# A change to a kernel

A Trainium2 kernel in raw Bass. Each change is traced through the code before it is run; then its result is given, and at the end why.

## The inputs

From the reference program:

~~~python
D_MODEL = 2048
BATCH = 1
SEQ = 256
DEPTH = 1
HEAD_DIM = 128
GRID_W = 64
Q_BLOCK = 128
EPS = 1e-6
A_HEADS = D_MODEL // (2 * HEAD_DIM)
A_KV_HEADS = A_HEADS // 4
A_GROUP = A_HEADS // A_KV_HEADS
A_ROPE_THETA = 10000.0
AXIAL_DIM = HEAD_DIM // 2
B_VDIM = 2 * HEAD_DIM
B_HEADS = D_MODEL // (2 * B_VDIM)
PARTIAL_ROPE_DIM = HEAD_DIM // 4
PARTIAL_ROPE_THETA = 500000.0
A_Q = A_HEADS * HEAD_DIM
A_KV = A_KV_HEADS * HEAD_DIM
B_QK = B_HEADS * 2 * HEAD_DIM
B_V = B_HEADS * B_VDIM
D_IN = A_Q + 2 * A_KV + 2 * B_QK + B_V
D_MIX = A_Q + B_V
D_FF = 5632
DEPTH_2 = 2
CTX_LEN = 256
POOL_WIDTH = D_MODEL // 4
CONV_WIDTH = D_MODEL // 4
NA_WIDTH = D_MODEL - POOL_WIDTH - CONV_WIDTH
MIX_WIDTH = POOL_WIDTH + NA_WIDTH + CONV_WIDTH
POOL_WINDOWS = (2, 4, 8, 16)
POOL_GROUP = POOL_WIDTH // len(POOL_WINDOWS)
NA_HEAD_DIM = 64
NA_HEADS = NA_WIDTH // NA_HEAD_DIM
NA_KH = 8
NA_KW = 16
ROPE_THETA = 10000.0
CONV_K = 31
NORM_EPS = 1e-6
LN_EPS = 1e-5
OFF_A_V = 0
def setup_inputs(seed=0):
    out = dict(first_inputs(seed))
    for name, value in second_inputs(seed + 1).items():
        if name != "x":
            out[name + "_2"] = value
    return out
def setup_inputs(seed=0):
    import zlib
    import numpy as np
    out = dict(_drawn_inputs(seed))
    spreads = {}
    factors = {'ffn1_norm': 5.081,
     'mix_norm': 3.025,
     'a_q_norm': 8.0,
     'a_k_norm': 8.0,
     'b_q_norm': 4.934,
     'b_k_norm': 4.578,
     'b_subln': 5.887,
     'ffn2_norm': 8.0,
     'out_norm': 2.875,
     'ctx_2': 2.794,
     'b_mod_2': 8.0,
     'norm_g_2': 8.0,
     'pool_scale_2': 4.243,
     'na_rpb_2': 24.703,
     'conv_dw_b_2': 57.762,
     'conv_ln_g_2': 42.021,
     'conv_ln_b_2': 64.0,
     'conv_pw_b_2': 60.247,
     'final_norm_g_2': 21.201}
    for name, (base, spread) in spreads.items():
        noise = np.random.default_rng([zlib.crc32(name.encode()), seed]).standard_normal(out[name].shape)
        drawn = base * np.exp(spread * noise) if base else spread * noise
        out[name] = __import__('jax').numpy.asarray(drawn.astype(out[name].dtype))
    for name, factor in factors.items():
        out[name] = (out[name] * factor).astype(out[name].dtype)
    return out
~~~

## The kernel

This version passes the check below. Parts that the changes do not touch are left out, as marked.

~~~python
from contextlib import ExitStack
import numpy as np
import concourse.bass as bass
from concourse import mybir
F32 = mybir.dt.float32
F32R = mybir.dt.float32r
ACT = mybir.ActivationFunctionType
ALU = mybir.AluOpType
AX = mybir.AxisListType.X
P = 128
D = 2048
KT = D // P
# ... lines 13 to 19 left out
A_HEADS, B_HEADS = 8, 4
# ... lines 21 to 67 left out
def build(nc, a, out, xs_dram):
    ctx = ExitStack()
    with ctx:
        sem_names = """raw0 raw1 raw2 raw3 hi_made lo_made pieces_used acc_done acc_taken tp_done tg_full tg_hi
            tg_lo ss_made var_made sd_made const_in rows_in cols_made cols_taken gate_act dve_step
             x_in0 x_in1 x_in2 x_in3 sq_made oh_hi oh_lo rope_in roped qk_ss qk_sd cg_done cg_taken s_done m_ready p_made pn_made
            o_done o_taken lam_e ob_made x4_in xs_out ctx_in c_raw c_again modg0 modg1 modd0 modd1 mod_done silu_c
# ... lines 75 to 78 left out
        S = {n: ctx.enter_context(nc.semaphore(n)) for n in sem_names}
# ... lines 80 to 103 left out
        vd = at("vd", Q + 12 * K1, [P, 2, B_HEADS * L])
        qkT = at("qkT", Q + 36 * K1, [P, 26, L])
        ob = at("ob", Q + 62 * K1, [P, B_HEADS, 2, L])
# ... lines 107 to 172 left out
        obs = keep("obs", [P, 2 * B_HEADS])
# ... lines 174 to 210 left out
        phase("at1", 0, 0, B_HEADS)
# ... lines 212 to 319 left out
        def chunk_pieces(pe, src, nt, p0, kts, bank, free, after=None, before=None, apart=False, between=None):
# ... lines 321 to 404 left out
        def o_total(n):
            return B_HEADS + 8 * (3 if n > 0 else 0) + 8 * (2 if n > 1 else 0)
# ... lines 407 to 418 left out
        def _(sp):
# ... lines 420 to 459 left out
            for ly in range(2):
# ... lines 461 to 489 left out
                sp.wait_ge(S["o_taken"], o_total(ly + 1))
# ... lines 491 to 498 left out
        def _(act):
# ... lines 500 to 768 left out
                    if j in (12, 13):
                        t = j - 12
                        act.wait_ge(S["acc_taken"], phases["ca1"].taken)
                        square(sqj2[:, t], x4[:, 2 + t, 3 * CH:D], ssp[:, 2 + t, 3:4])
                    if j == 15:
                        z_root(2, 4)
                if 16 * c + j == 28:
                    z_take(zst2, 1, 1, 3)
                for n in ctx_kts(16 * c + j):
                    z_hi(phases["n41"], n, (1,))
            units = 0
            cgs = 12
            for ly in range(2):
                nt = NT[ly]
                z_side = (ca0_side, ca1_side)[ly]
                def ca_side(c, j, ly=ly, nt=nt, z_side=z_side):
                    z_side(c, j)
                    ph = phases[f"ca{ly}"]
                    if c in (2, 4) and 5 <= j < 5 + nt:
                        act.wait_ge(S["acc_taken"], ph.taken + c * nt)
                        t = j - 5
                        if c == 2:
                            act.activation(ca[:, 1, t], ca[:, 1, t], ACT.Sigmoid).then_inc(S["sig_made"], 1)
                        else:
                            act.activation(ca[:, 4, t], ca[:, 4, t], ACT.Silu).then_inc(S["ag_made"], 1)
                    if c == 3 and j in (2, 3, 8, 9):
                        k = (2, 3, 8, 9).index(j)
                        if k == 0:
                            act.wait_ge(S["pad_made"], 2 * (ly + 1))
                        act.wait_ge(S["yt_done"], 4 * ly + k + 1)
                        act.activation(yT[:, k, 0:nt // 2, PAD:PAD + L],
                                       tp[k % 2][:, 0:nt * P].rearrange("p (s n) -> p s n", n=L),
                                       ACT.Copy).then_inc(S["yt_taken"], 1)
                    if (c, j) in pool_places(ly)[1]:
                        g = pool_places(ly)[1].index((c, j))
                        act.wait_ge(S["pl_done"], 4 * ly + g + 1)
                        act.activation(pdT[:, g, 0:nt * P], cg[g % 2][:, 0:nt * P], ACT.Copy).then_inc(S["pl_taken"], 1)
                for n in range(LOOK):
                    z_side(0, n)
                stream(phases[f"ca{ly}"].pieces, 5, after=ca_side)
                def gate_c(c, j, ly=ly, nt=nt):
                    if c == 0 and 5 <= j < 5 + nt:
                        act.wait_ge(S["acc_taken"], phases[f"ca{ly}"].taken + 5 * nt)
                        act.activation(gC[:, j - 5], ca[:, 2, j - 5], ACT.Silu).then_inc(S["gc_made"], 1)
                for k, (nm_, _, n_, _) in enumerate(SEGS[ly]):
                    stream(phases[f"s{ly}{nm_}"].pieces, n_, after=gate_c if k == 0 else None)
                U = 6 if nt == 4 else 4
                u0, v0, kinds = units, units // 2, kinds_of(nt)
                act.wait_ge(S["acc_taken"], phases[f"mx{ly}"].taken)
                act.activation(qkvg[:, 3, 0:nt], qkvg[:, 3, 0:nt], ACT.Silu).then_inc(S["gates_made"], 1)
                act.wait_ge(S["z_made"], (5 if ly else 0) + 1)
                act.activation(sv[:, 0:nt], sv[:, 0:nt], ACT.Sqrt).then_inc(S["cf_sd"], 1)
                for t in range(nt):
                    k = (4 if ly else 0) + t
                    act.wait_ge(S["cz_done"], k + 1)
                    if t >= 2:
                        act.wait_ge(S["pw_done"], k - 1)
                    for c in range(4):
                        ins = act.activation(sT[:, t % 2, c * P:(c + 1) * P], cg[t % 2][:, c * P:(c + 1) * P], ACT.Silu,
                                             scale=cvec[:, 8 + 4 * ly + c:9 + 4 * ly + c],
                                             bias=cvec[:, 16 + 4 * ly + c:17 + 4 * ly + c])
                    ins.then_inc(S["s_made"], 1)
                def take_k(p):
                    act.wait_ge(S["cg_done"], cgs + 2 * p + 2)
                    act.activation(Tk[p % 2][:], cg[1][:], ACT.Copy).then_inc(S["cg_taken"], 1)
                def na_exp(u):
                    s = u % 4
                    act.wait_ge(S["m_ready"], 16 + u0 + u + 1)
                    if kinds[u % U][1] < 2:
                        act.activation(pr[:, s], pr[:, s], ACT.Exp, bias=nm4[:, s, 0:1], scale=-1.0,
                                       accum_out=sm4[:, s, 0:1]).then_inc(S["p_made"], 1)
                    else:
                        for t in range(2):
                            cols = slice(t * L, (t + 1) * L)
                            ins = act.activation(pr[:, s, cols], pr[:, s, cols], ACT.Exp, bias=nm4[:, s, t:t + 1], scale=-1.0,
                                                 accum_out=sm4[:, s, t:t + 1])
                        ins.then_inc(S["p_made"], 1)
                def na_pt(u):
                    act.wait_ge(S["pt_done"], u0 + u + 1)
                    act.wait_ge(S["o_done"], 12 + v0 + max(u // 2 - 1, 0))
# ... lines 849 to 862 stand in the diff
                    na_exp(u)
                na_pt(0)
                na_pt(1)
                if G == 2:
                    take_k(1)
                na_groups(step, nt)
                units += 8 * U
                cgs += 16
                def o_hi(n, ly=ly, nt=nt):
                    ph, dst = phases[f"mx{ly}"], hT[0][:, kt_of(n), 0:nt * P]
                    if n in O_TURNED:
                        k = O_TURNED.index(n)
                        act.wait_ge(S["tp_done"], ph.turns + k + 1)
                        act.activation(dst, o_bank(nt, k), ACT.Copy).then_inc(S["tg_hi"], 1)
                    else:
                        act.wait_ge(S["o_taken"], o_total(ly + 1))
                        act.activation(tok_tiles(dst), head_rows(nt, n), ACT.Copy).then_inc(S["tg_hi"], 1)
                def o2_side(c, j, ly=ly, nt=nt):
                    if c == 0 and j < 16:
                        o_hi(j)
                    for i in gate_at(nt, c, j - 6):
                        who, k = strip_of(nt, i)
                        act.wait_ge(S["gs_done"], 8 * ly + i + 1)
                        act.activation(gatb[:, who, k * CH:(k + 1) * CH], cg[i % 2][:], ACT.Copy).then_inc(S["gs_taken"], 1)
                    if c == 0:
                        return
                    for t in range(nt):
                        if j == 5 + 2 * (t // 2) + t % 2:
                            act.wait_ge(S["acc_taken"], phases[f"o2{ly}"].taken + nt * (c - 1) + t + 1)
                            square(sqj2[:, t % 2], x4[:, t, (c - 1) * CH:c * CH], ssp[:, t, c - 1:c])
                    if ly == 0 and j == 10:
                        z_take(zst2, 1, 0, c - 1)
                    if ly == 0 and j == 12:
                        z_take(zst2, 1, 1, c - 1)
                    if c == 3 and j == 14:
                        act.activation(zs[:, 5:6], ones[:, 0:1], ACT.Sqrt)
                    if ly == 0 and c == 3 and j == 15:
                        last_sums(ly, nt)
                        z_take(zst2, 1, 0, 3)
                def last_sums(ly, nt):
                    for t in range(2):
                        act.wait_ge(S["acc_taken"], phases[f"o2{ly}"].taken + 3 * nt + t + 1)
                        square(sqj2[:, t], x4[:, t, 3 * CH:D], ssp[:, t, 3:4])
                    z_root(0, 2)
                for n in range(LOOK):
                    o_hi(n)
                stream(phases[f"o2{ly}"].pieces, 4, last=ly == 1, after=o2_side)
                if ly:
                    last_sums(ly, nt)
            act.wait_ge(S["rs_made"], norms[0])
            act.wait_ge(S["w_made"], x_w[0] + 8)
            act.activation(x4[:, 0], x4[:, 0], ACT.Copy, scale=zs[:, 0:1]).then_inc(S["y_made"], 1)
            act.wait_ge(S["y_made"], 1)
            act.dma_start(out_v[:, 0], x4[:, 0]).then_inc(S["y_out"], 16)
            act.wait_ge(S["y_out"], 32)
        @block.vector
        def _(dve):
            link = Link(dve, S["dve_step"])
            norms = [0, 0]
            sums = [0]
            def group_lo(g, dst, dst_hi, src):
                dve.wait_ge(S["tg_hi"], g + 1)
                dve.tensor_tensor(dst, src, dst_hi, ALU.subtract).then_inc(S["tg_lo"], 1)
            def sum_squares(nt):
                sums[0] += 8
                dve.wait_ge(S["sq_made"], sums[0])
                link(dve.tensor_reduce(ss[:, 0:nt], ssp[:, 0:nt], AX, ALU.add))
                norms[0] += 1
                dve.tensor_scalar(rs[:, 0:nt], ss[:, 0:nt], 1.0 / D, EPS, ALU.mult, ALU.add).then_inc(S["var_made"], 1)
            def reciprocal_root(nt):
                dve.wait_ge(S["sd_made"], norms[0])
                dve.reciprocal(rs[:, 0:nt], sd[:, 0:nt]).then_inc(S["rs_made"], 1)
            def x_lo(ph, v, c):
                for f in range(2):
                    dve.wait_ge(S["tg_hi"], ph.groups + 2 * c + f + 1)
                    for k in range(2):
                        kt = 4 * c + 2 * f + k
                        ins = dve.scalar_tensor_tensor(out=h1[1][:, kt, :], in0=tp[f][:, k * L:(k + 1) * L],
                                                       scalar=vec[:, v * KT + kt:v * KT + kt + 1],
                                                       in1=h1[0][:, kt, :].bitcast(F32), op0=ALU.mult, op1=ALU.subtract)
# ... lines 943 to 1178 left out
            def diff_out(h):
                dve.wait_ge(S["o_done"], 9 + h)
                dve.tensor_copy(ob[:, h], tp[1][:].rearrange("p (t n) -> p t n", n=L)).then_inc(S["o_taken"], 1)
            def diff_squares(h):
                dve.wait_ge(S["o_taken"], h + 1)
# ... lines 1184 to 1375 left out
            for ly in range(2):
# ... lines 1377 to 1446 left out
                U = 6 if nt == 4 else 4
                u0, v0, kinds = units, units // 2, kinds_of(nt)
                dve.wait_ge(S["acc_taken"], phases[f"mx{ly}"].taken)
                cg0 = 12 + 16 * ly
                G = U // 2
# ... lines 1452 to 1475 left out
                def na_gate(g):
                    s, t = 2 * g % 4, kinds[2 * g % U][1]
                    n = 2 if t == 2 else 1
                    dve.wait_ge(S["p_made"], 16 + u0 + 2 * g + 2)
                    wait(dve, "gr_made", v0 + g - 1)
                    link(dve.reciprocal(rr4[:, s:s + 2, 0:n], sm4[:, s:s + 2, 0:n]))
                    for k in range(n):
                        gv = qkvg[:, 3, t + k, g // G * P:(g // G + 1) * P].rearrange("p (e d) -> p e d", d=NA_D)
                        ins = dve.tensor_tensor(gv, gv, rr4[:, s:s + 2, k:k + 1].broadcast_to([P, 2, NA_D]), ALU.mult)
                    ins.then_inc(S["gr_made"], 1)
                def na_out(g):
# ... lines 1487 to 1489 left out
                    block = qkvg[:, 3, t:t + n, g // G * P:(g // G + 1) * P]
                    dve.wait_ge(S["gt_done"], v0 + g + 1)
                    dve.tensor_copy(block, tok_tiles(acc[3][:, cols])).then_inc(S["gt_taken"], 1)
                    dve.wait_ge(S["o_done"], 12 + v0 + g + 1)
                    dve.wait_ge(S["gt_taken"], v0 + g + 1)
                    dve.tensor_tensor(block, tok_tiles(acc[2][:, cols]), block, ALU.mult).then_inc(S["o_taken"], 1)
                def step(g):
                    p = g // G
                    na_gate(g - 1)
                    if g % G == (G - 2) and p < 7:
                        take_q(p + 1)
                    for u in (2 * g + 2, 2 * g + 3):
                        if g + 1 < 8 * G:
# ... lines 1503 to 1534 left out
                if G == 2:
# ... lines 1536 to 1610 left out
        def _(pe):
# ... lines 1612 to 1798 left out
            def diff_values(h):
                pe.wait_ge(S["cg_taken"], 9 + h)
                pe.wait_ge(S["acc_taken"], phases["i1"].taken + (16 if h < 2 else 18))
                if h:
                    pe.wait_ge(S["o_taken"], h)
# ... lines 1804 to 1920 left out
            for ly in range(2):
# ... lines 1922 to 1955 left out
                            ins = pe.matmul(cg[t % 2][:, g * P:(g + 1) * P], pdT[:, g, t * P:(t + 1) * P], wpool[:, g, :],
                                            start=True, stop=True)
                        ins.then_inc(S["py_done"], 1)
                z_stream(phases[f"ca{ly}"], phases[f"n4{ly}"], nt, ca_side)
                pe.wait_ge(S["tg_lo"], phases[f"ca{ly}"].groups)
                before = nt
                for nm_, _, n_, snt in SEGS[ly]:
                    if snt == 2:
                        pair_stream(phases[f"s{ly}{nm_}"], hT_tile, n_, int(nm_ == "q"))
                    else:
                        stream(phases[f"s{ly}{nm_}"], hT_tile, n_, snt, before=before)
                    before = snt
                pe.wait_ge(S["py_taken"], 4 * ly + nt)
                fill(cg[0], 4)
                pe.wait_ge(S["conv_step"], 132 * (ly + 1))
                pe.wait_ge(S["yt_taken"], 4 * (ly + 1))
                for t in range(nt):
                    pe.wait_ge(S["acc_taken"], phases[f"mx{ly}"].taken - 4 + t + 1)
                    for c in range(4):
                        ins = pe.transpose(acc[t][:, c * P:(c + 1) * P], cv[:, c, t * P:(t + 1) * P], ident[:])
                    ins.then_inc(S["cf_done"], 1)
                def normed_turn(t):
                    pe.wait_ge(S["z_made"], (5 if ly else 0) + t + 2)
                    if t >= 2:
                        pe.wait_ge(S["s_made"], (4 if ly else 0) + t - 1)
                    for c in range(4):
                        ins = pe.transpose(cg[t % 2][:, c * P:(c + 1) * P], zb[:, t % 2, c * P:(c + 1) * P], ident[:])
                    ins.then_inc(S["cz_done"], 1)
                def pointwise(t):
                    k = (4 if ly else 0) + t
                    pe.wait_ge(S["s_made"], k + 1)
                    if t >= 2:
                        pe.wait_ge(S["yc_made"], k - 1)
                    for c in range(4):
                        ins = pe.matmul(tp[t % 2][:], sT[:, t % 2, c * P:(c + 1) * P], cpw[:, c, :], start=(c == 0),
                                        stop=(c == 3))
                    ins.then_inc(S["pw_done"], 1)
                U = 6 if nt == 4 else 4
                u0, v0, kinds = units, units // 2, kinds_of(nt)
                G = U // 2
                def staged(p):
                    pe.wait_ge(S["st_dve"], 8 * ly + p + 1)
                    pe.wait_ge(S["cg_taken"], cgs + 2 * p)
                    for m in range(2):
                        for k in range(nt if m == 0 else 4):
                            ins = pe.transpose(cg[m][:, k * P:(k + 1) * P], qkvg[:, m, k, p * P:(p + 1) * P], ident[:])
                        ins.then_inc(S["cg_done"], 1)
                def na_scores(g):
                    pair, t = g // G, kinds[2 * g % U][1]
                    if g % G == 0:
                        pe.wait_ge(S["cg_taken"], cgs + 2 * pair + 2)
                    pe.wait_ge(S["m_ready"], 16 + u0 + 2 * g)
                    q, kk = Tq[pair % 2], Tk[pair % 2]
                    for tt in range(1 if t < 2 else 2):
                        for e in range(2):
                            r = slice(e * NA_D, (e + 1) * NA_D)
                            if t < 2:
                                ins = pe.matmul(acc[e][:], q[r, t * P:(t + 1) * P], kk[r, :], start=True, stop=True)
                            else:
                                ins = pe.matmul(acc[e][:, tt * L:(tt + 1) * L], q[r, L + tt * P:L + (tt + 1) * P],
                                                kk[r, L:2 * L], start=True, stop=True)
                            if t < 2 or tt:
                                ins.then_inc(S["s_done"], 1)
                def na_turn(u):
                    pe.wait_ge(S["p_made"], 16 + u0 + u + 1)
                    pe.wait_ge(S["pt_taken"], max(u0 + u - 1, 0))
                    for j in range(4):
                        src = pr[:, u % 4, j * P:(j + 1) * P] if kinds[u % U][1] < 2 else \
                            pr[:, u % 4, (j % 2) * L + j // 2 * P:(j % 2) * L + j // 2 * P + P]
                        ins = pe.transpose(tp[u % 2][:, j * P:(j + 1) * P], src, ident[:])
                    ins.then_inc(S["pt_done"], 1)
                def na_gate(g):
                    t, c0 = kinds[2 * g % U][1], g % 2 * L
                    pe.wait_ge(S["gr_made"], v0 + g + 1)
                    pe.wait_ge(S["o_taken"], B_HEADS + v0 + max(g - 1, 0))
                    for k in range(2 if t == 2 else 1):
                        ins = pe.transpose(acc[3][:, c0 + k * P:c0 + (k + 1) * P],
                                           qkvg[:, 3, t + k, g // G * P:(g // G + 1) * P], ident[:])
                    ins.then_inc(S["gt_done"], 1)
                def na_values(g):
# ... lines 2036 to 2041 stand in the diff
                                            qkvg[:, 2, first + j, pair_cols(0, g // G, e * NA_D, NA_D)],
                                            pt[:, (2 * g + e) % 4, j * w:(j + 1) * w], start=(j == 0), stop=(j == n - 1))
                    ins.then_inc(S["o_done"], 1)
                def step(g):
                    p = g // G
                    if g % G == (G - 2) and p < 7:
# ... lines 2048 to 2058 stand in the diff
                    if t + 1 < nt:
                        normed_turn(t + 1)
                    if t == 0:
                        pe.wait_ge(S["cf_in"], 32 * (ly + 1))
                    if t == nt - 1:
                        pe.wait_ge(S["s_made"], (4 if ly else 0) + nt)
                        staged(0)
                    pointwise(t)
                na_scores(0)
                na_scores(1)
                pe.wait_ge(S["yc_made"], (4 if ly else 0) + nt)
                na_turn(0)
                na_turn(1)
                if G == 2:
                    staged(1)
                na_groups(step, nt)
                units += 8 * U
                cgs += 16
                pe.wait_ge(S["pt_taken"], units)
                ring = 8 // nt
                def o_turn(n, ly=ly, nt=nt, ring=ring):
                    ph, kt, k = phases[f"mx{ly}"], kt_of(n), O_TURNED.index(n)
                    if k >= ring:
                        pe.wait_ge(S["tg_lo"], ph.groups + O_TURNED[k - ring] + 1)
                    if k in (2, 3):
                        pe.wait_ge(S["o_taken"], o_total(ly + 1))
                    for t in range(nt):
                        src = ya[:, t, kt * P:(kt + 1) * P] if kt < 4 else gC[:, t, (kt - 12) * P:(kt - 11) * P]
                        ins = pe.transpose(o_bank(nt, k)[:, t * P:(t + 1) * P], src, ident[:])
                    ins.then_inc(S["tp_done"], 1)
                for n in range(ring):
                    o_turn(n)
                def o2_side(c, j, ly=ly, nt=nt, ring=ring, o_turn=o_turn):
                    if c == 0 and j + ring in O_TURNED:
                        o_turn(j + ring)
                    for i in gate_at(nt, c, j - 1):
                        pe.wait_ge(S["gate_diag"], 8 * ly + i + 1)
                        wait(pe, "gs_taken", 8 * ly + i - 1)
                        pe.matmul(cg[i % 2][:], ones[:], dg[:, i % 2], start=True, stop=True).then_inc(S["gs_done"], 1)
                    if ly == 0 and c and j in (8, 10):
                        t0 = j - 8
                        pe.wait_ge(S["acc_taken"], phases["o20"].taken + 4 * (c - 1) + t0 + 2)
                        z_turn(x4, t0, (c - 1) * CH)
                ph = phases[f"o2{ly}"]
                for c in range(4):
                    def free(t, c=c, ph=ph, nt=nt, ly=ly):
                        if c == 0:
                            pe.wait_ge(S["o_taken"], o_total(ly + 1))
                        elif nt == 4:
                            pe.wait_ge(S["acc_taken"], ph.taken + nt * (c - 1) + t + 1)
                        elif c > 1:
                            pe.wait_ge(S["acc_taken"], ph.taken + nt * (c - 2) + t + 1)
                    def x_ready(t):
                        if t == 2:
                            pe.wait_ge(S["acc_taken"], phases["ca1"].taken - 2)
                            z_turn(x4, 0, 3 * CH)
                    b = first_bank(nt, c)
                    chunk_pieces(pe, hT_tile, nt, ph.pieces + 16 * c, 16, acc[b:b + nt], free, lambda j, c=c: o2_side(c, j),
                                 (lambda j, ly=ly: pe.wait_ge(S["tg_lo"], phases[f"mx{ly}"].groups + j + 1))
                                 if c == 0 else None, c == 3, x_ready if c == 3 else None)
                if ly == 0:
                    pe.wait_ge(S["gs_taken"], 8)
                    rows_over(2, 0, 2)
                    fill(cg[1], 4)
        @block.gpsimd
        def _(pool):
            def gain_load(c):
                wait(pool, "w_made", 2 * c)
                pool.dma_start(ogc[:], row_bc(a["out_norm"][0:1, c * CH:(c + 1) * CH], CH)).then_inc(S["og_in"], 16)
            def ctx_load(c):
                if c == 0:
                    pool.wait_ge(S["tg_lo"], phases["d2"].groups)
                else:
                    pool.wait_ge(S["zt_taken"], 2 + 4 * (c - 1))
                    pool.wait_ge(S["sq_made"], 26 + 6 * (c - 1))
                pool.dma_start(cst[:], ctx_v[:, :, c * CH:(c + 1) * CH]).then_inc(S["ctx_in"], 16)
            gain_load(0)
            pool.wait_ge(S["x_in3"], 16)
            for n in range(6 * FC):
                mod_load(pool, n)
# ... lines 2139 to 2189 left out
    arrays.update(cosa=cosa, sina=sina, cosb=cosb, sinb=sinb, cosn=cosn, sinn=sinn, pmat=pool_matrices(),
                  ident=np.eye(P, dtype=np.float32))
# ... lines 2192 to 2198 left out
~~~

## The check

Each version is built for the chip and then run in the instruction-level simulator with its race detector on. The run must end, and the outputs must be finite and agree with the reference within bounds. A version can fail by a data race, a semaphore race, a deadlock, NaN or inf, wrong values, a read of memory that it has not written, or a refusal by the build. The simulator fills memory that was never written with NaN and refuses most reads of bytes that still belong to an earlier tile.

## Change 1, to the kernel above

~~~diff
--- before.py
+++ after.py
@@ -849,14 +849,14 @@
                     act.activation(pt[:, u % 4], tp[u % 2][:], ACT.Copy).then_inc(S["pt_taken"], 1)
                 def step(g):
                     p = g // G
+                    for u in (2 * g - 2, 2 * g - 1):
+                        if g > 1:
+                            na_pt(u)
                     if g % G == (G - 2) and p < 7:
                         take_k(p + 1)
                     for u in (2 * g + 2, 2 * g + 3):
                         if g + 1 < 8 * G:
                             na_exp(u)
-                    for u in (2 * g, 2 * g + 1):
-                        if g < 8 * G:
-                            na_pt(u)
                 G = U // 2
                 take_k(0)
                 for u in range(4):
@@ -2036,6 +2036,7 @@
                     t, c0 = kinds[2 * g % U][1], g % 2 * L
                     w, first, n = (P, 0, 4) if t < 2 else (L, 2, 2)
                     pe.wait_ge(S["pt_taken"], u0 + 2 * g + 2)
+                    pe.wait_ge(S["o_taken"], B_HEADS + v0 + g)
                     for j in range(n):
                         for e in range(2):
                             ins = pe.matmul(acc[2][e * NA_D:(e + 1) * NA_D, c0:c0 + w],
@@ -2048,11 +2049,11 @@
                         staged(p + 1)
                     if g + 1 < 8 * G:
                         na_scores(g + 1)
+                    na_values(g - 1)
+                    na_gate(g - 1)
                     for u in (2 * g, 2 * g + 1):
                         if g < 8 * G:
                             na_turn(u)
-                    na_gate(g - 1)
-                    na_values(g - 1)
                 fill(cg[0], 6)
                 normed_turn(0)
                 for t in range(nt):
~~~

### Trace

1. Hunks in order.
- ACT `step(g)`: the loop `for u in (2 * g, 2 * g + 1)` with `na_pt` goes. A loop over `2g-2, 2g-1` under `g > 1` is put first, ahead of `take_k` and `na_exp`. It touches `tp[u % 2]`, `pt[:, u % 4]`, `pt_taken`.
- PE `na_values(g)`: gains `pe.wait_ge(S["o_taken"], B_HEADS + v0 + g)`, guarding `acc[2]`.
- PE `step(g)`: `na_values(g - 1)`, then `na_gate(g - 1)`, now stand before the `na_turn` pair; formerly turns, gate, values. Touches `acc[2]`, `acc[3]`, `tp`, `o_done`, `gt_done`, `pt_done`.

2. Is every unit still turned out exactly once? `na_groups` is not printed. The calls `na_gate(g - 1)`, the guards `g < 8 * G` and the separate `take_k(1)` for G = 2 imply g = 1 .. 8G. Units 0 and 1 come from the explicit `na_pt(0)`, `na_pt(1)`. Step 1 takes none, step 2 takes 2 and 3, and step 8G takes 16G-2 and 16G-1. With U = 6, G = 3, the last are 46 and 47, so 48 in all; with G = 2, 32. `pe.wait_ge(S["pt_taken"], units)` is therefore reachable.

3. Can ACT and PE now wait on each other?
- ACT step g waits `pt_done` for unit 2g-1, made by the turns ending PE step g-1. Its `o_done` target is 12+v0+g-2, which is values(g-3), from PE step g-2.
- PE step g: `na_values(g-1)` waits `pt_taken` >= u0+2g, given by the first lines of ACT step g (by the prologue when g = 1).
- `na_turn(2g+1)` waits `p_made` for unit 2g+1, from ACT step g-1 (or the first four exps), and `pt_taken` u0+2g.

At g = 1, values(0) follows pt(0), pt(1); turns 2 and 3 follow; ACT step 2 then takes them. At g = 24, values(23) needs units 46, 47, which ACT step 24 takes from turns of PE step 23. Every edge points backward or to an earlier line of the same step.

4. Does `take_k` after `na_pt` stall PE? `staged(p + 1)` runs early in PE step g; its keys are first needed by `na_scores` at the next step's new pair. ACT's moved `na_pt` needs only PE step g-1. No cycle arises.

5. Is the new `o_taken` value right and reachable? `na_out` increments once per group, after `diff_out` gave 4. In layer 1, v0 = 24, agreeing with `o_total`'s 8 * 3. For `na_values(g-1)` the target is 4+v0+g-1, meaning outs 0 .. g-2 are done. The first trip asks only 4+v0, already held. `na_out(g-2)` needs `gt_done` v0+g-1 and `o_done` 12+v0+g-1, both from PE step g-1.

The call to `na_out` in the DVE `step` lies in left-out lines. Placed as out(g-1) in step g, out(g-2) belongs to DVE step g-1. Placed as out(g-2) after the score loop, it needs at most `na_scores(g+1)`, which PE issues before the new wait. Neither placement closes a cycle.

6. Does values-before-gate expose `acc[2]`? Formerly the preceding gate waited `gr_made` and an older `o_taken`. The Trainium skill's page on PSUM says two engines on one bank and quadrant collide even at disjoint columns, so alternating halves `c0` alone would not suffice. The added wait puts values(g-1) after out(g-2), the final `acc[2]` read by DVE before this group. out(g-1) itself waits `o_done`.

7. And `acc[3]`? `na_gate(g-1)` now follows that wait on the same queue, so `gt_taken` copy g-2, a prerequisite of `o_taken`, has finished. `gr_made` v0+g still orders its `qkvg` source.

8. Do `tp` and `pt` slots survive? `na_turn(u)` waits `pt_taken` u0+u-1, so unit u-2 has left its `tp` bank. `na_pt(2g-2)` overwrites the `pt` slot of unit 2g-6, whose reader is values(g-3), exactly the `o_done` target in step 3.

9. Do `pr` and `sm4` change hands safely? Exp(2g+2) still waits `m_ready`; the DVE fill of that slot follows `na_gate(g-1)` in its step. The fill's own waits are left out. Unit 2g-2 is turned in PE step g-1, as before, so such a wait remains satisfiable.

10. No new operand or name appears. The riskiest access is the PE write to `acc[2]` ahead of the gate; `pe.wait_ge(S["o_taken"], B_HEADS + v0 + g)` closes it. The forecast is a pass, with residual doubt in the left-out DVE lines.

Verdict before the run: it passes the check (chance of passing: 88 in 100).

### Result

The version passed the check.

## Why change 1 passed

A near version failed with a data race:

~~~text
PsumBankConflict: PSUM bank conflict (core 0): PE WRITE(acc2) and the earlier DVE READ(acc2) both use PSUM bank 2, partitions 0-31, and nothing orders them: the earlier instruction is DVE instruction #3022 and engine PE is only synchronized with DVE instructions through #3020.
Prior Instruction I-13703 : DVE TensorTensor wait:S[gt_taken]>=1 out=[dt.float32@qkvg_93_set+12288:[[16384, 128], [1, 128]]] in=[dt.float32@acc2_set:[[512, 128], [1, 128]], dt.float32@qkvg_93_set+12288:[[16384, 128], [1, 128]]] op=AluOpType.mult  update:S[o_taken]++1
[cut]
~~~

From that version to this one:

~~~diff
--- before.py
+++ after.py
@@ -2037,4 +2037,5 @@
                     w, first, n = (P, 0, 4) if t < 2 else (L, 2, 2)
                     pe.wait_ge(S["pt_taken"], u0 + 2 * g + 2)
+                    pe.wait_ge(S["o_taken"], B_HEADS + v0 + g)
                     for j in range(n):
                         for e in range(2):
~~~

The easiest break was the PE write to `acc[2]`. With `na_values(g - 1)` ahead of `na_gate(g - 1)`, values(g) no longer follows gate(g)'s `pe.wait_ge(S["gr_made"], v0 + g + 1)`. In the kernel before the change that wait likely put values(g) after DVE's `na_out(g - 1)`; the call to `na_out` is not printed. Gate(g)'s own `o_taken` target reaches only out(g-2).

The added `pe.wait_ge(S["o_taken"], B_HEADS + v0 + g)` replaces that protection: g outs past the four of `diff_out` and the `v0` outs of an earlier layer means out(0) to out(g-1) of this layer, each counted on the multiply that reads `acc[2]`.

The near version differs by this line alone. Its message names DVE's TensorTensor with `wait:S[gt_taken]>=1`, which is out(0) of layer 0, and a PE write with PE synchronized only through #3020, short of #3022. The PE instruction is not shown; it is likely values(1), whose `c0` is L, so other columns of the same bank.

The rule that decides is in the message (same bank and partitions, nothing orders them). The Trainium skill's PSUM page agrees: two engines on one bank and quadrant collide even at disjoint columns.

The new wait closes no cycle in the printed lines: out(g-1) needs gate(g-1) and values(g-1), both issued one PE step earlier.

On a chip. No chip run of this version is shown, and a pass in the simulator leaves that open.

The trace in hindsight. The forecast was right. Step 6 decided it: it saw that alternating halves of one bank do not suffice and that the added wait puts values(g-1) after out(g-2). Recounted: 48 and 32 units; `o_taken` target 4+v0+g-1 for values(g-1); `pt_taken` u0+2g; ACT's `o_done` target 12+v0+g-2, met by values(g-3). All hold. Step 6 did not say which old wait covered out(g-2); that was `gr_made`, likely. Step 2 inferred the range of `na_groups`, step 5 tried two placements of the unseen `na_out` call, and step 9 left the fill's waits open. The pass settles these doubts for the simulator: the run ends and no race is reported.

To carry over. When a PE write to a shared PSUM bank is moved ahead of a block that holds waits, list which of those waits ordered the other engine's last read of that bank, and check that a wait still ahead of the write, old or new, covers that same read, even if the columns alternate.
